# A change to a kernel

A Trainium2 kernel in raw Bass. Each change is traced through the code before it is run; then its result is given, and at the end why.

## The inputs

From the reference program:

~~~python
D_MODEL = 1024
BATCH = 1
SEQ = 1024
DEPTH = 1
D_MIX = D_MODEL
D_RWKV = D_MIX // 2
D_CONV = D_MIX - D_RWKV
HEAD_DIM = 64
N_RWKV_HEADS = D_RWKV // HEAD_DIM
N_CONV_GROUPS = D_CONV // HEAD_DIM
W_LORA = 32
A_LORA = 32
V_LORA = 32
G_LORA = 96
CONV_WIDTH = 31
FFN_CONV_WIDTH = 3
D_FF = 2816
GLU_COLS = 2 * D_CONV
RWKV_COLS = 3 * D_RWKV + W_LORA + A_LORA + G_LORA
COLS_FIRST = GLU_COLS + RWKV_COLS
COLS_REST = COLS_FIRST + V_LORA
RMS_EPS = 1e-6
LN_EPS = 1e-5
GN_EPS = 64e-5
CHUNK = 64
N_META = 16
PAD = CHUNK - N_META
A_KDIM = 128
A_HEADS = D_MODEL // A_KDIM
A_FDIM = A_HEADS * A_KDIM
A_WIDTH = D_MODEL // 2
A_VDIM = A_WIDTH // A_HEADS
POOL_WINDOWS = (2, 4, 8, 16)
B_GROUPS = 4
B_WIDTH = D_MODEL // 2
B_GDIM = B_WIDTH // B_GROUPS
N_BRANCH = 2
SPLITS = (A_FDIM, 2 * A_FDIM, 2 * A_FDIM + A_WIDTH, 2 * A_FDIM + 2 * A_WIDTH,
          2 * A_FDIM + 2 * A_WIDTH + B_WIDTH, 2 * A_FDIM + 2 * A_WIDTH + B_WIDTH + D_MODEL)
CONV_W = 3
EPS = 1e-6
def setup_inputs(seed=0):
    out = dict(first_inputs(seed))
    for name, value in second_inputs(seed + 1).items():
        if name != "x":
            out[name + "_2"] = value
    return out
def setup_inputs(seed=0):
    import zlib
    import numpy as np
    out = dict(_drawn_inputs(seed))
    spreads = {}
    factors = {'decay_up': 3.453,
     'lnx_b': 8.0,
     'cconv_b': 4.359,
     'cln_b': 8.0,
     'ffn_conv_b': 6.46,
     'meta_tokens_2': 4.113,
     'lb_logits_2': 3.359,
     'norm1_g_2': 2.817,
     'b_f_2': 8.0,
     'head_norm_g_2': 5.998,
     'conv_b_2': 64.0,
     'pool_scale_2': 2.812,
     'norm2_g_2': 8.0}
    for name, (base, spread) in spreads.items():
        noise = np.random.default_rng([zlib.crc32(name.encode()), seed]).standard_normal(out[name].shape)
        drawn = base * np.exp(spread * noise) if base else spread * noise
        out[name] = __import__('jax').numpy.asarray(drawn.astype(out[name].dtype))
    for name, factor in factors.items():
        out[name] = (out[name] * factor).astype(out[name].dtype)
    return out
~~~

## The kernel

This version passes the check below. Parts that the changes do not touch are left out, as marked.

~~~python
import itertools
from collections import namedtuple
from contextlib import ExitStack
import concourse.bass as bass
from concourse import mybir
import numpy as np
ALU = mybir.AluOpType
ACT = mybir.ActivationFunctionType
AX = mybir.AxisListType
F32 = mybir.dt.float32
F32R = mybir.dt.float32r
P = 128
T = 1024
D = 1024
KD = D // P
NT = T // P
META = 16
T2 = T + META
T2P = T2 + META
SPAN = -(-T // 3)
SPAN_AT = [0, SPAN, T - SPAN]
THIRD = -(-T2 // 6) * 2
THIRDS = [(0, THIRD), (THIRD, THIRD), (2 * THIRD, T2 - 2 * THIRD)]
# ... lines 24 to 39 left out
def param_rows():
    pieces, first, row = [], {}, 0
    for name, rows in PARAMS:
        first[name] = row
# ... lines 44 to 52 left out
def shape_constants():
# ... lines 54 to 72 left out
    at, first = 0, {}
    for name, a in out.items():
        first[name] = (at, a.shape[1])
        at += a.shape[1]
    return np.ascontiguousarray(np.concatenate(list(out.values()), axis=1).astype(np.float32)), first
# ... lines 78 to 84 stand in the diff
        eng.wait_ge(self.sem, (j + 1) * self.turn + self.next)
        eng.sem_inc(self.sem, n)
        self.next = (self.next + n) % self.turn
    def by(self, instruction, name):
        assert self.names[self.next] == name, (self.names[self.next], name)
# ... lines 90 to 96 stand in the diff
MIXED = 196064
TOKENS = 196576
SLOT = 183168
# ... lines 100 to 105 left out
LOW = 3584
WOUT_SMALL = 17920
class Scope:
    used = []
    def __init__(self, nc, tag, side="left", at=None):
        self.nc, self.tag, self.side, self.at, self.ctx = nc, tag, side, at, ExitStack()
# ... lines 112 to 115 left out
    def sb(self, name, shape, dt=F32):
        if self.at is None:
            return self.ctx.enter_context(self.nc.sbuf_tensor(f"{self.tag}_{name}", shape, dt, side=self.side))
        first = -(-self.at // 128) * 128 if dt == F32R else -(-self.at // 32) * 32
        self.at = first + 4 * int(np.prod(shape[1:]))
        return self.nc.alloc_sbuf_tensor_at(f"{self.tag}_{name}", shape, dt, offset=first)
    def ps(self, name, shape, dt=F32):
        return self.ctx.enter_context(self.nc.psum_tensor(f"{self.tag}_{name}", shape, dt))
# ... lines 124 to 127 left out
    def block(self):
# ... lines 129 to 145 left out
def run(nc, tag, *stages):
    with Scope(nc, tag) as s:
        block = s.block()
# ... lines 149 to 169 left out
    at, n = CONST_AT[name]
    return consts[:, at:at + n]
def first_norm(nc, ins, consts, table, ident, turned, x_src, gain, hi, lo, col_mu, col_landed, following):
    with Scope(nc, "norm1", at=TOKENS1) as s:
# ... lines 174 to 183 left out
        eps_ready, sums_ready, std_ready, rstd_ready, normed_ready = (
            s.sem(n) for n in ("eps_ready", "sums_ready", "std_ready", "rstd_ready", "normed_ready"))
        turned_ready, hi_ready, lo_ready, rows_turned, table_ready = (
            s.sem(n) for n in ("turned_ready", "hi_ready", "lo_ready", "rows_turned", "table_ready"))
        row_bank = turned[0][:, 0:ROW_TILES, :]
        def columns(i):
# ... lines 190 to 293 left out
        self.raw = s.sb("w_raw", [P, KD, P])
        self.spare = spare.sb("w_raw_spare", [P, KD, P])
        self.hi = s.sb("w_hi", [P, 2, KD, P], F32R)
        self.lo = s.sb("w_lo", [P, 2, KD, P], F32R)
        self.landed = [s.sem(f"w_landed{e}") for e in range(2)]
        self.hi_ready = s.sem("w_hi_ready")
        self.lo_ready = projected.lo_ready
        self.product_ready = projected.product_ready
# ... lines 302 to 305 left out
    def load(self, sp, n, slot, src, first=False):
# ... lines 307 to 311 left out
    def split_hi(self, nc, act, n, turn, slot, m=P, first=False):
# ... lines 313 to 317 left out
    def split_lo(self, eng, tensor_tensor, n, slot, m=P):
        eng.wait_ge(self.hi_ready, n + 1)
        tensor_tensor(self.lo[:, slot, :, 0:m], self.raw_of(n, m),
                                self.hi[:, slot, :, 0:m], ALU.subtract).then_inc(self.lo_ready, 1)
# ... lines 322 to 333 left out
    order = [("low", 0, 64), ("low", 1, 96)] + [("rkv", n, P) for n in (4, 5, 6, 7, 0, 1, 2, 3, 8, 9, 10, 11)]
# ... lines 335 to 346 left out
        def cols(c0, n=P):
# ... lines 348 to 423 left out
            def split_lo(n):
                st.split_lo(dve, nc.vector.tensor_tensor, n, n % 2, rows(n))
# ... lines 426 to 478 left out
RAWS = 3
EARLY = 4
# ... lines 481 to 495 left out
QUARTERS = T // QTOK
BLOCKS = PAIRS * QTOK // C1
ADMIT = ["decay0", "iclr0", "decay1", "iclr1", "sum", "kkx0", "kkx1"]
def quarter_pieces():
    order = [(n, 0) for n in ADMIT] + [("lba0", 0), ("lba1", 0)]
    for i in range(QUARTERS):
        more, back = i + 1 < QUARTERS, i > 0
# ... lines 503 to 516 left out
    def at(offset, name, dt=F32R):
        return Scope(nc, "wout1", at=offset).sb(name, [P, D], dt)
    raw = [at(offset, f"raw{e}", F32) for e, offset in enumerate(WOUT1_SLOTS[2 * EARLY:])]
    places = [(WOUT1_SLOTS[2 * n], WOUT1_SLOTS[2 * n + 1]) for n in range(EARLY)]
# ... lines 521 to 525 left out
    place = quarter_pieces()
# ... lines 527 to 548 left out
        lba, xt, lm1, xx, lm0, kk, tt = (at(slots[n]).sb(name, shape) for n, (name, shape) in enumerate((
            ("lba", inner), ("xt", inner), ("lm1", inner), ("xx", inner), ("lm0", inner), ("kk", rows), ("tt", inner))))
        late = at(HIDDEN1 + 3 * 4 * P)
# ... lines 552 to 576 left out
        consts_landed, ups_landed, run_landed, expand_landed, made, low_ready = (
            s.sem(n) for n in ("consts_landed", "ups_landed", "run_landed", "expand_landed", "made", "low_ready"))
# ... lines 579 to 1562 left out
def project_and_norm(nc, tag, w, hi, lo, x, ident, gain, x_src, following, post_gain=None, x_dst=None,
                     meta_src=None, early=None, first_sum=None, mixed=None):
    c0 = META if meta_src is not None else 0
    tile_at = [0, 1, NT, 4, 2, 5, 3, 6, 7] if meta_src is not None else [0, 1, 4, 2, 5, 3, 6, 7]
    tiles = len(tile_at)
    order = WOUT1_ORDER if early else list(range(KD))
    done = EARLY if early else 0
    with Scope(nc, tag, at=WOUT1_REST if early else STAGE) as s:
        if mixed:
# ... lines 1572 to 1574 left out
            raw = [raws.sb(f"raw{e}", [P, D]) for e in range(RAWS)]
            normed = Scope(nc, tag, at=WOUT2_NORMED).sb("normed", [P, 2, D])
            s.at = WOUT2_REST
        else:
            w_hi, w_lo = ([t[order.index(k)][:] for k in range(KD)] for t in (early.w_hi, early.w_lo))
            raw = early.raw
# ... lines 1581 to 1602 left out
        product_ready, x_ready, normed_ready, turned_ready, hi_ready, lo_ready = (
            s.sem(n) for n in ("product_ready", "x_ready", "normed_ready", "turned_ready", "hi_ready", "lo_ready"))
# ... lines 1605 to 1612 left out
        def columns(n):
# ... lines 1614 to 1619 left out
        def turned_of(n):
            return turned[(n + tiles) % 2] if mixed else ([turned[0]] * (tiles - 2) + following.late_turned)[n]
# ... lines 1622 to 1630 left out
        def sync(sp):
# ... lines 1632 to 1643 left out
            sp.dma_start(gains[:], gain.broadcast_to((P, D))).then_inc(gains_landed, 16)
            if post_gain is not None:
                sp.dma_start(post_gains[:], post_gain.broadcast_to((P, D))).then_inc(gains_landed, 16)
# ... lines 1647 to 1651 left out
            else:
                sp.dma_start(x[:, 2:NT, :], x_src[:, 2:NT, :]).then_inc(x_landed, 16)
# ... lines 1654 to 1663 stand in the diff
            for n in range(done, KD):
                k = order[n]
                if mixed and n == 1:
                    pool.wait_ge(mixed.w_lo_ready, KD - 2)
                elif mixed and WOUT2_AFTER[n]:
                    pool.wait_ge(mixed.product_ready, WOUT2_AFTER[n])
                pool.wait_ge(w_hi_ready, n + 1 - done)
                nc.gpsimd.tensor_tensor(w_lo[k], raw[n % RAWS][:], w_hi[k], ALU.subtract).then_inc(w_lo_ready, 1)
# ... lines 1672 to 1681 left out
        def tensor(pe):
# ... lines 1683 to 1690 left out
            def turn(i):
# ... lines 1692 to 1700 left out
                    pe.wait_ge(following.summed_sem, following.summed(tile_at[summed_tile], "T2"))
# ... lines 1702 to 1721 left out
            for i in range(2, tiles):
                if mixed or i > 2:
                    pe.wait_ge(psum_free, i - (1 if mixed else 2))
                for n, k in enumerate(order):
# ... lines 1726 to 1729 left out
                    if i >= 3 and n == KD - 1:
                        turn(i - 1)
                    mm = product(i, k)
                mm.then_inc(product_ready, 1)
            pe.wait_ge(lo_ready, tiles - 2)
            pe.wait_ge(psum_free, tiles - 1)
# ... lines 1736 to 1742 stand in the diff
            def statistics(i, src, scratch, col, sums_sem, std_sem):
                m = rows(i)
                nc.scalar.activation(scratch, src, ACT.Square, accum_out=sums[0:m, col:col + 1]).then_inc(
# ... lines 1746 to 1749 left out
            def split(i):
                act.wait_ge(turned_ready, i + 1)
                nc.scalar.activation(hi[:, :, columns(i)], turned_of(i)[:, :, 0:rows(i)], ACT.Copy).then_inc(
# ... lines 1753 to 1780 left out
        def vector(dve):
# ... lines 1782 to 1801 left out
            for i in range(tiles):
# ... lines 1803 to 1816 left out
                else:
                    dve.wait_ge(product_ready, i + 1)
                    vec.tensor_tensor(tokens(i), flat, tokens(i), ALU.add).then_inc(x_ready, 1)
# ... lines 1820 to 1827 stand in the diff
                vec.scalar_tensor_tensor(normed[0:m, i % 2, :], tokens(i), inv[0:m, 2 * i:2 * i + 1], gains[0:m, :],
                                         ALU.mult, ALU.mult).then_inc(normed_ready, 1)
                if i == 2:
                    split(1)
                if before == 4:
# ... lines 1833 to 1846 stand in the diff
def feed_forward(nc, tag, ins, table, ident, hi, lo, f, second, post_gain, out_dst, x_src=None, gain=None, meta_src=None,
                 new_hi=None, new_lo=None, join=None, following=None):
# ... lines 1849 to 1853 left out
    c0 = META if second else 0
    ctx = 2 if second else 0
    func = ACT.Silu if second else ACT.Gelu_apprx_tanh
    half = KD // 2
    DOWN = [f"down{t}" for t in range(2 * NT)]
    CHUNKS = [DOWN[0:4], DOWN[4:8], DOWN[8:12], DOWN[12:16]]
    act_names = ["dhi", "x", "hi_P7", "hid_hi", "hi_P3", "hi_P4", "c11", "hi_P2", "hi_P1", "hi_P6", "convg", "gelu", "hi_P5"]
    pool_names = ["dlo", "lo_P7", "lo_P3", "lo_P4", "lo_P2", "S1", "S3", "lo_P1", "S2", "S4", "lo_P6", "lo_P5"]
    dve_names = ["hid", "u2", "hid_lo"] + CHUNKS[0] + ["u3", "c22"] + CHUNKS[1] + ["c12", "down8", "tapga", "down9",
# ... lines 1863 to 1868 left out
    pe_names = ["P1", "P6", "P5", "P2"] + CHUNKS[0] + ["P7"] + CHUNKS[1] + ["P3"] + CHUNKS[2] + ["P4"] + CHUNKS[3]
    with Scope(nc, tag, at=STAGE if second else STAGE1) as s:
        slot = Scope(nc, tag, at=SLOT)
        low = Scope(nc, tag, at=LOW)
        r03 = slot.sb("r03", [P, 2, half, P])
        w03 = [slot.sb(f"w03{n}", [P, 2, half, P], F32R) for n in ("h", "l")]
        w12 = [low.sb(f"w12{n}", [P, 2, half, P], F32R) for n in ("h", "l")]
# ... lines 1876 to 1882 stand in the diff
        hid_at = s.at
        hid_hi, hid_lo = (s.sb(n, [P, 2, T], F32R) for n in ("hid_hi", "hid_lo"))
        y = s.sb("y", [P, 3 * SPAN] if second else [P, 2, T])
        ug, uu = s.sb("ug", [P, ctx + T]), s.sb("uu", [P, T])
# ... lines 1887 to 1889 left out
        R11, R12, R21, R22 = r03[:, 0], r03[:, 1], r12[:, 0], r12[:, 1]
# ... lines 1891 to 1896 left out
        b12, b22 = ((hi[:, k0:k0 + half, last_half], lo[:, k0:k0 + half, last_half]) for k0 in (0, half))
# ... lines 1898 to 1906 left out
        accs = [acc[:, n, :] for n in range(3 if second else 4)] + [out[1][:, 1, :]]
        def tile_rows(ap):
# ... lines 1909 to 1929 stand in the diff
        turned = [o[:, 0:2, :].rearrange("p a b -> p (a b)").rearrange("p (f m) -> p f m", f=KD) for o in out]
        tail = Scope(nc, tag, at=t_at + 4 * D)
        post_gains, xs = tail.sb("post_gains", [P, D])[:], tail.sb("xs", [P, 2, D])
# ... lines 1933 to 1936 left out
        tail = Scope(nc, tag, at=LOW)
        gains, meta = tail.sb("gains", [P, D])[:], tail.sb("meta", [P, D])[0:META, :]
        spare = ug[:, 0:D]
        normed = y
# ... lines 1941 to 1946 stand in the diff
        G = Made(s.sem("pool_made"), pool_names)
        plain_hi, plain_lo, plain_up, plain_y, plain_tap, plain_g, plain_hid, plain_hid_hi, plain_hid_lo = (
            s.sem(n) for n in ("plain_hi", "plain_lo", "plain_up", "plain_y", "plain_tap", "plain_g", "plain_hid",
                               "plain_hid_hi", "plain_hid_lo"))
        t_step, t_hi_ready, t_pool_lo, t_dve_lo = (s.sem(n) for n in ("t_step", "t_hi_ready", "t_pool_lo", "t_dve_lo"))
        last_hid, last_hid_hi, last_hid_lo = (s.sem(n) for n in ("last_hid", "last_hid_hi", "last_hid_lo"))
        last_hi_ready, last_lo_ready, eps_ready, post_gains_landed, product_ready = (
            s.sem(n) for n in ("last_hi_ready", "last_lo_ready", "eps_ready", "post_gains_landed", "product_ready"))
# ... lines 1955 to 1958 left out
        else:
            drained, stored, x_ready, lo_ready = join.drained, join.stored, join.x_ready, join.lo_ready
            meta_landed, gains_landed, sums_ready, std_ready, inv_ready = (
                s.sem(n) for n in ("meta_landed", "gains_landed", "sums_ready", "std_ready", "inv_ready"))
            normed_ready, turned_ready, hi_ready = (s.sem(n) for n in ("normed_ready", "turned_ready", "hi_ready"))
            xs_landed = [s.sem(f"xs_landed{e}") for e in range(2)]
# ... lines 1965 to 1971 stand in the diff
                turn(2 * h + 4, 0, True)
            for g in range(ALONE + 1, groups):
                turn(g, g % 2, False, last=g == LAST)
# ... lines 1975 to 1987 left out
            sp.dma_start(r12_flat, down[g * P:(g + 1) * P, :]).then_inc(last_landed, 16)
        def first_load(sp):
# ... lines 1990 to 1996 stand in the diff
            def turn(g, par, has_down, first=False, last=False):
                j = turn_of(g)
                if first:
                    sp.wait_ge(plain_up, 2)
                    load_down(sp, 0)
                if has_down:
                    G.wait(sp, j, "dlo")
                    sp.sem_inc(cleared, 1)
                    load_down(sp, g)
                if not last:
# ... lines 2007 to 2015 left out
                    if not (isinstance(g, int) and g + 2 > LAST):
                        G.wait(sp, j, "lo_P6")
                        sp.sem_inc(cleared, 1)
                        load_block(sp, g + 2, "11")
            sp.wait_ge(plain_lo, 1)
            load_block(sp, 1, "11")
            load_block(sp, 1, "12")
            sp.wait_ge(plain_lo, 2)
            load_block(sp, 1, "21")
            load_block(sp, 1, "22")
            G.wait(sp, 0, "lo_P6")
            load_block(sp, 2, "11")
            turns(sp, turn)
            j = turn_of(LAST)
            G.wait(sp, j, "lo_P3")
            if following is not None:
                following.first_load(sp)
            G.wait(sp, j, "lo_P4")
# ... lines 2034 to 2055 left out
                    sp.dma_start(xs[:, i % 2, :], x_src[:, i + 2, :]).then_inc(xs_landed[i % 2], 16)
        def plain_operands(n):
# ... lines 2058 to 2074 stand in the diff
            return SUM_STEPS.index((t, name)) + 1
        def t_part(t, name, part):
            return BLOCKS[name][0][:, part, :, (t - 4) * P:(t - 3) * P]
        def t_raw_of(t, name):
            return t_raw[t][BLOCKS[name][1]]
        def t_split_hi(act, t, name):
            act.wait_ge(t_step, summed(t, name))
            nc.scalar.activation(t_part(t, name, 0), t_raw_of(t, name), ACT.Copy).then_inc(t_hi_ready, 1)
        def t_split_lo(eng, tensor_tensor, t, name, sem):
            eng.wait_ge(t_hi_ready, HI_ORDER.index((t, name)) + 1)
# ... lines 2085 to 2097 stand in the diff
            cols = slice(c0 + (t - 4) * P, c0 + (t - 3) * P)
# ... lines 2099 to 2105 stand in the diff
                    "T1": (t1, t1, l11, ALU.subtract, "T1a"), "T2": (t2, b22, t1, ALU.subtract, "T1"),
                    "T4a": (t4, h21, t2, ALU.subtract, "T2"), "T4": (t4, t4, l21, ALU.add, "T4a")}
            for name in names:
# ... lines 2109 to 2114 stand in the diff
        emitted = []
        def gpsimd(pool):
            tt = nc.gpsimd.tensor_tensor
            def split_lo(j, name, slot_, raw, back=0):
                A.wait(pool, j, f"hi_{name}")
                G.by(tt(slots[slot_][1], raw, slots[slot_][0], ALU.subtract), f"lo_{name}")
            def next_group(g, j):
                split_lo(j, "P2", 3, R12)
                pool.wait_ge(landed["21"], (g + 2) * 16)
                pool.wait_ge(landed["22"], (g + 2) * 16)
                G.by(tt(S1, R21, R22, ALU.add), "S1")
                pool.wait_ge(landed["11"], (g + 2) * 16)
                G.wait(pool, j, "S1")
                G.by(tt(R21, R11, R21, ALU.subtract), "S3")
                split_lo(j, "P1", 0, R11)
                G.wait(pool, j, "lo_P1")
                G.by(tt(R11, S1, R11, ALU.subtract), "S2")
                G.wait(pool, j, "S2")
                G.by(tt(R12, R12, R11, ALU.subtract), "S4")
            def turn(g, par, has_down, first=False, last=False):
# ... lines 2135 to 2141 left out
                split_lo(j, "P3", 1, R12)
                split_lo(j, "P4", 2, R22)
                if last:
                    return
                next_group(g, j)
# ... lines 2147 to 2160 stand in the diff
                if n % 2:
                    tt(last_w[n][:, 1, :], r12_flat, last_w[n][:, 0, :], ALU.subtract).then_inc(last_lo_ready, 1)
                else:
                    tt(last_w[n][:, 1, :].rearrange("p (a b) -> p a b", a=2), d_raw,
                       last_w[n][:, 0, :].rearrange("p (a b) -> p a b", a=2), ALU.subtract).then_inc(last_lo_ready, 1)
        def plain_pieces(e):
            if second and e == 0:
                return [(out[0][:, b, 0:SPAN + 2], META - 2 + t0, SPAN + 2) for b, t0 in enumerate(SPAN_AT)]
            return [(out[e][:, h, :], c0 + 512 * h, 512) for h in range(2)]
        def plain_product(e, outs):
            w = plain_operands(e)[0]
            for k in range(KD):
                for part, (a, b) in enumerate(((w[0], hi), (w[0], lo), (w[1], hi))):
                    for o, first, n in outs:
# ... lines 2175 to 2185 stand in the diff
                for k in range(half):
                    for part, (a, x) in enumerate(((w[0], b[0]), (w[0], b[1]), (w[1], b[0]))):
                        for n, o in enumerate(outs):
                            rhs = x[:, k, :] if columns is None else x[:, columns[0] + k, columns[1][n]]
# ... lines 2190 to 2205 left out
            def turn(g, par, has_down, first=False, last=False):
# ... lines 2207 to 2274 left out
            def turn_tile(n):
                pe.wait_ge(normed_ready, n + 1)
                if n >= 2:
                    pe.wait_ge(lo_ready, n - 1)
                m = new_rows(n)
                src = normed[:, (n + 1) % 2, :] if n else meta
                for i in range(KD):
# ... lines 2282 to 2296 stand in the diff
            for k in range(4):
                pe.wait_ge(last_lo_ready, k + 1)
# ... lines 2299 to 2302 left out
                for i in range(2):
                    if k == 0 and second and i:
                        A.wait(pe, j, "c11")
# ... lines 2306 to 2320 left out
            pe.wait_ge(lo_ready, 4)
            following.first_dense(pe)
            turn_tile(NT - 1)
            pe.wait_ge(lo_ready, 7)
            following.second_dense(pe)
            turn_tile(NT)
            following.rest_of_second(pe)
        def plain_split_hi(act, n):
# ... lines 2329 to 2335 stand in the diff
            plain_split_hi(act, 0)
        def scalar(act):
# ... lines 2338 to 2340 left out
            def statistics(n, src, scratch, col, sums_sem, std_sem):
                m = src.shape[0]
                activation(scratch, src, ACT.Square, accum_out=sums[0:m, col:col + 1]).then_inc(sums_sem, 1)
# ... lines 2344 to 2356 left out
            def plain_conv(n):
                act.wait_ge(plain_up, n + 1)
                g, e = n // 2, n % 2
                if second:
                    if g:
                        act.wait_ge(plain_hid, g)
                    dst, src = y3, out[0][:, :, 2:SPAN + 2]
                else:
                    if g:
                        act.wait_ge(plain_hid_lo, g)
                    dst, src = y[:, e, :], flat[e]
                activation(dst, src, ACT.Identity, scale=column(g, taps + 2 * wide, e), bias=column(g, bias, e)).then_inc(
                    plain_y, 1)
            def plain_activate(g):
                act.wait_ge(plain_tap, 2 * g + 1)
                activated = y[:, 0:3 * SPAN] if second else y[:, 0, :]
# ... lines 2373 to 2380 stand in the diff
                    act.wait_ge(last_landed, 16 * (n // 2 + 1))
                    src = r12_flat
                else:
                    act.wait_ge(d_landed, 16 * (LAST - 2 + n // 2))
                    src = d_raw
                dst = last_w[n][:, 0, :]
                activation(dst if n % 2 else dst.rearrange("p (a b) -> p a b", a=2), src, ACT.Copy).then_inc(
                    last_hi_ready, 1)
            def turn(g, par, has_down, first=False, last=False):
# ... lines 2390 to 2411 left out
                M.wait(act, j, "P6")
                G.wait(act, j, "S4", back=1)
                split_hi("P3", 1, R12)
                M.wait(act, j, "P5")
                act.wait_ge(landed["22"], (g + 1) * 16)
                split_hi("P4", 2, R22)
                if last:
                    last_split(0)
                M.wait(act, j, "P2")
                V.wait(act, j, "tapgb", back=1)
                if second:
                    activation(ug[:, 0:2], flat[0][:, 0:2], ACT.Copy)
                    A.by(activation(ug[:, 2:514].rearrange("p (a b) -> p a b", a=2), a_main, ACT.Copy), "c11")
                else:
                    A.by(activation(ug[:, 0:512], a_main, ACT.Copy), "c11")
                if last:
                    A.skip(act, j, 3)
                    last_split(1)
                else:
                    act.wait_ge(landed["12"], (g + 2) * 16)
                    split_hi("P2", 3, R12)
                    act.wait_ge(landed["11"], (g + 2) * 16)
# ... lines 2434 to 2445 left out
                if last:
                    A.skip(act, j, 1)
                    M.wait(act, j, "P7")
                    last_split(2)
                else:
                    G.wait(act, j, "S1")
                    M.wait(act, j, "P4")
                    split_hi("P5", 2, S1)
                if not second:
                    V.wait(act, j, "c21")
# ... lines 2456 to 2487 stand in the diff
            if not second:
                act.wait_ge(meta_landed, 16)
                V.wait(act, j, "tapgb")
                statistics(0, meta, ug[0:META, 0:D], 0, sums_ready, std_ready)
# ... lines 2492 to 2516 left out
        def vector(dve):
# ... lines 2518 to 2536 left out
            def normalise(n):
# ... lines 2538 to 2541 left out
                src, dst = (f[:, n - 1, :], normed[:, (n + 1) % 2, 0:D]) if n else (meta, meta)
# ... lines 2543 to 2549 left out
            def plain_taps(n):
                g, e = n // 2, n % 2
                if second and e:
                    return
                dve.wait_ge(plain_y, g + 1 if second else n + 1)
                for back, at in ((1, taps + wide), (2, taps)):
                    if second:
                        last = vec.scalar_tensor_tensor(y3, out[0][:, :, 2 - back:2 - back + SPAN], column(g, at, e), y3,
                                                        ALU.mult, ALU.add)
                    else:
                        last = vec.scalar_tensor_tensor(y[:, e, back:T], flat[e][:, 0:T - back], column(g, at, e),
                                                        y[:, e, back:T], ALU.mult, ALU.add)
                    if back == 1:
                        last.then_inc(plain_first, 1)
                        dve.wait_ge(plain_first, g + 1 if second else n + 1)
                last.then_inc(plain_tap, 1)
            plain_first = s.sem("plain_first")
            def plain_hidden(g):
                dve.wait_ge(plain_g, g + 1)
                if second:
                    dve.wait_ge(plain_up, 2 * g + 2)
                    if g:
                        dve.wait_ge(plain_hid_lo, g)
                    at = SPAN_AT[2]
                    vec.tensor_tensor(staged[:, 0:at], flat[1][:, 0:at], y[:, 0:at], ALU.mult)
                    vec.tensor_tensor(staged[:, at:T], flat[1][:, at:T], y[:, 2 * SPAN:3 * SPAN], ALU.mult).then_inc(
                        plain_hid, 1)
                    dve.wait_ge(plain_hid, g + 1)
                    dve.sem_inc(plain_tap, 1)
                else:
                    dve.wait_ge(plain_tap, 2 * g + 2)
                    vec.tensor_tensor(staged, staged, y[:, 0, :], ALU.mult).then_inc(plain_hid, 1)
            def plain_hidden_lo(g):
                dve.wait_ge(plain_hid_hi, g + 1)
                vec.tensor_tensor(hid_lo[:, g % 2, :], staged, hid_hi[:, g % 2, :].bitcast(F32), ALU.subtract).then_inc(
                    plain_hid_lo, 1)
# ... lines 2586 to 2588 left out
            def turn(g, par, has_down, first=False, last=False):
# ... lines 2590 to 2607 left out
                else:
                    A.wait(dve, j, "gelu", back=1)
                    V.wait(dve, j, "c21" if second else "tapub", back=1)
                    V.by(vec.tensor_tensor(staged, staged, y0, ALU.mult), "hid")
                M.wait(dve, j, "P6")
                A.wait(dve, j, "x")
                late = ug[:, ctx + 512:ctx + T]
                V.by(vec.tensor_tensor(late, bank_b, xbuf, ALU.add), "u2")
                if first:
                    V.skip(dve, j, 1)
                else:
                    A.wait(dve, j, "hid_hi")
# ... lines 2620 to 2623 left out
                M.wait(dve, j, "P7")
# ... lines 2625 to 2654 left out
            V.start(dve)
            V.skip(dve, 0, len(dve_names))
# ... lines 2657 to 2667 stand in the diff
            V.wait(dve, j, "c21" if second else "tapub")
            vec.tensor_tensor(staged, staged, y0, ALU.mult).then_inc(last_hid, 1)
# ... lines 2670 to 2673 left out
            vec.tensor_tensor(hid20[1][:, 1, :], staged, hid20[1][:, 0, :].bitcast(F32), ALU.subtract).then_inc(
# ... lines 2675 to 2725 left out
    first = 3 * len(FIRST_BLOCKS) + 3 * u + sum(s < u for s in LONGER)
# ... lines 2727 to 2729 left out
def mixer_pieces():
    order = []
# ... lines 2732 to 2735 left out
    for u in range(H * UNITS):
        dense = pieces_of_slot(u)
# ... lines 2738 to 2750 left out
def mixer2(nc, ins, consts, table, ident, hi, lo, proj, oa, ob, join, branch):
    w = ins["w_in_2"][0]
    place = mixer_pieces()
    slots = H * UNITS
    tail_pieces = range(pieces_of_slot(slots)[0], 3 * CHUNKS2)
    def piece(block, b):
# ... lines 2757 to 2759 left out
        raw = slot.sb("raw", [P, KD, P])
        kt = s.sb("kt", [P, 2, 2, P])
        S = s.sb("S", [P, 2, N])
# ... lines 2763 to 2765 left out
        s.at = STAGE + 4 * D
# ... lines 2767 to 2781 left out
        at = [0]
# ... lines 2783 to 2791 left out
        at[0] = 0
# ... lines 2793 to 2803 left out
        hi_ready, lo_ready, head_active, og_active = (
            s.sem(n) for n in ("hi_ready", "lo_ready", "head_active", "og_active"))
# ... lines 2806 to 3322 left out
            def dense(p):
                dense_piece(pe, p)
# ... lines 3325 to 3472 left out
    def at(offset, name, shape, dt=F32):
        return Scope(nc, "branch", at=offset).sb(name, shape, dt)
    raw = [at(a, f"raw{e}", [P, KD, P]) for e, a in enumerate((108544, 182528))]
# ... lines 3476 to 3483 left out
    raw, w_hi, w_lo, gates, oa, ob = buffers
# ... lines 3485 to 3488 left out
        s.sem(n) for n in ("o_hi_ready", "o_lo_ready", "w_hi_ready", "w_lo_ready"))
    product_ready, gated, mixed, mix_hi_ready, mix_lo_ready = (
        s.sem(n) for n in ("product_ready", "gated", "mixed", "mix_hi_ready", "mix_lo_ready"))
    split = [(oa[0][:, k, :], oa[1][:, k, :], oa_full[:, k, :]) for k in range(4)]
    pieces = [(c, m, bank) for bank, (c, m) in enumerate(THIRDS)]
# ... lines 3494 to 3540 left out
        for hi, _, full in split:
# ... lines 3542 to 3555 left out
        for n, (hi, lo, full) in enumerate(split):
# ... lines 3557 to 3585 left out
        first = [blk1.sb(n, [P, KD, T], F32R) for n in ("hi", "lo")]
        second = [blk2.sb(n, [P, KD, T2P], F32R)[:, :, 0:T2] for n in ("hi", "lo")]
# ... lines 3588 to 3603 left out
            hi = g.sb("hi", [P, KD, T], F32R)
# ... lines 3605 to 3617 left out
    hi, lo = second
# ... lines 3619 to 3633 left out
    hi, lo = second
# ... lines 3635 to 3659 left out
~~~

## The check

Each version is built for the chip and then run in the instruction-level simulator with its race detector on. The run must end, and the outputs must be finite and agree with the reference within bounds. A version can fail by a data race, a semaphore race, a deadlock, NaN or inf, wrong values, a read of memory that it has not written, or a refusal by the build. The simulator fills memory that was never written with NaN and refuses most reads of bytes that still belong to an earlier tile.

## Change 1, to the kernel above

~~~diff
--- before.py
+++ after.py
@@ -78,7 +78,10 @@
 CONSTS, CONST_AT = shape_constants()
 class Made:
     def __init__(self, sem, names):
-        self.sem, self.names, self.turn, self.next = sem, list(names), len(names), 0
+        self.sem, self.names, self.before, self.turn, self.next = sem, list(names), list(names), len(names), 0
+    def order(self, names):
+        assert sorted(names) == sorted(self.names)
+        self.before, self.names = self.names, list(names)
     def start(self, eng):
         eng.sem_inc(self.sem, self.turn)
     def skip(self, eng, j, n):
@@ -90,7 +93,8 @@
         self.next = (self.next + 1) % self.turn
         instruction.then_inc(self.sem, 1)
     def wait(self, eng, j, name, back=0):
-        eng.wait_ge(self.sem, (j + 1 - back) * self.turn + self.names.index(name) + 1)
+        names = self.before if back else self.names
+        eng.wait_ge(self.sem, (j + 1 - back) * self.turn + names.index(name) + 1)
 FEATURES = 18944
 STAGE1 = FEATURES + 2 * KD * T * 4
 STAGE = FEATURES + 2 * KD * T2P * 4
@@ -1654,10 +1658,13 @@
             following.first_load(sp)
             if x_dst is not None:
                 for i in range(NT):
+                    if i == NT - 1:
+                        following.second_load(sp)
                     sp.wait_ge(x_ready, i + 1)
                     sp.dma_start(x_dst[:, tile_at[i], :], x[:, tile_at[i], :]).then_inc(stored[i], 16)
-            sp.wait_ge(product_ready, tiles)
-            following.second_load(sp)
+            else:
+                sp.wait_ge(product_ready, tiles - 1)
+                following.second_load(sp)
             for sem in stored:
                 sp.wait_ge(sem, 16)
         def gpsimd(pool):
@@ -1736,7 +1743,7 @@
             following.first_dense(pe)
             turn(tiles - 1)
             pe.wait_ge(psum_free, tiles)
-            pe.wait_ge(lo_ready, tiles - 2)
+            pe.wait_ge(lo_ready, tiles - 1)
             following.second_dense(pe)
             pe.wait_ge(lo_ready, tiles)
         def scalar(act):
@@ -1820,8 +1827,6 @@
                 before = tile_at[i - 1] if 0 < i < tiles - 1 else None
                 if before in (4, 5):
                     following.token_sums(dve, before, turned_of(i - 1), ("T1a", "T3a"))
-                if i == tiles - 1:
-                    following.token_sums(dve, 5, turned_of(i), ("T4a", "T4"))
                 inverse(i, 2 * i, std_ready, inv_ready)
                 if i >= 2:
                     dve.wait_ge(turned_ready, i - 1)
@@ -1833,14 +1838,12 @@
                     following.token_sums(dve, 4, turned_of(i - 1), ("T1", "T2", "T3", "T4a", "T4"))
                 if before == 5:
                     following.token_sums(dve, 5, turned_of(i - 1), ("T1", "T2", "T3"))
+            dve.wait_ge(normed_ready, tiles)
             following.token_sums(dve, 6, turned_of(tiles - 2), ("T1a", "T3a", "T1"))
             split(tiles - 1)
+            following.token_sums(dve, 5, None, ("T4a",))
             following.token_sums(dve, 6, turned_of(tiles - 2), ("T2",))
             following.token_sums(dve, 7, turned_of(tiles - 1), ("T1a", "T3a", "T1", "T2"))
-            for t in (6, 7):
-                following.token_sums(dve, t, turned_of(tiles + t - 8), ("T3",))
-            for t in (6, 7):
-                following.token_sums(dve, t, turned_of(tiles + t - 8), ("T4a", "T4"))
             if zeroed is not None:
                 dve.wait_ge(zeroed, NT)
     return Stage(sync, gpsimd, tensor, scalar, vector), FirstWout(first_hi)
@@ -1876,7 +1879,7 @@
         r12 = low.sb("r12", [P, 2, half, P])
         S1_at = low.at
         S1 = low.sb("S1", [P, half, P])[:]
-        low_at = (LOW, S1_at - 4 * 2 * half * P, S1_at)
+        low_at = (LOW, S1_at)
         assert low.at <= FEATURES and slot.at <= MIXED
         t_at = s.at
         T4, T2_, T1, T3 = (s.sb(n, [P, 2, half, 512], F32R) for n in ("T4", "T2", "T1", "T3"))
@@ -1909,21 +1912,24 @@
             return ap.rearrange("p (k m) -> p k m", k=half)
         def place(name, at):
             return tile_rows(Scope(nc, tag, at=at).sb(name, [P, 512])[:])
-        w_at, r_at, s_at = low_at
+        w_at, s_at = low_at
         places = [place(f"t_place{n}", hid_at + 2048 * n) for n in range(8)]
-        low_places = [place(f"t_low{n}", a) for n, a in enumerate((r_at, r_at + 2048, s_at, w_at, w_at + 2048, w_at + 4096))]
+        w_places = [place(f"t_low{n}", w_at + 2048 * n) for n in range(4)]
+        s_place = place("t_s", s_at)
+        ug_places, uu_places = ([tile_rows(t[:, 512 * n:512 * n + 512]) for n in range(2)] for t in (ug, uu))
+        if second:
+            assert s.at + 2048 <= SLOT
+            meta_places = [place(f"t_meta{n}", STAGE + 4 * D + 2048 * n) for n in range(2)]
+            t_raw = {4: w_places[0:2] + [meta_places[0], s_place],
+                     5: w_places[2:4] + [meta_places[1], place("t_spare", s.at)],
+                     6: places[2:4] + places[6:8], 7: places[0:2] + [ug_places[1], ug_places[0]]}
+        else:
+            y_places = [tile_rows(y[:, 1, 512 * n:512 * n + 512]) for n in range(2)]
+            t_raw = {4: w_places[0:2] + [places[0], s_place], 5: places[2:4] + [places[1], uu_places[0]],
+                     6: [ug_places[0], y_places[1], uu_places[1], places[6]],
+                     7: [ug_places[1], y_places[0], places[7], places[2]]}
         late_turned = [] if second else [acc[:, b:b + 2, :].rearrange("p a b -> p (a b)").rearrange("p (k m) -> p k m", k=KD)
                                          for b in (2, 0)]
-        ug_place = tile_rows(ug[:, 0:512])
-        t_raw = {4: low_places[0:2] + [place("t_meta", STAGE + 4 * D) if second else places[0], low_places[2]],
-                 5: low_places[3:6] + [places[1]]}
-        if second:
-            t_raw[6] = places[2:6]
-            t_raw[7] = places[6:8] + [places[0], ug_place]
-        else:
-            y_places = [tile_rows(y[:, 1, 512 * n:512 * n + 512]) for n in (1, 0)]
-            for t in (6, 7):
-                t_raw[t] = [places[t - 4], y_places[t - 6]] + places[2 * t - 8:2 * t - 6]
         y3 = y[:, 0:3 * SPAN].rearrange("p (a b) -> p a b", a=3) if second else None
         a_main = flat[0][:, 2:1022].rearrange("p (a b) -> p a b", a=2)[:, :, 0:256] if second else bank_a
         sums_at = [acc[:, 0:2, :], out[0][:, 0:2, :], out[1][:, 0:2, :]] if second else [acc[:, 0:2, :], acc[:, 2:4, :]]
@@ -1941,6 +1947,8 @@
         landed = {n: s.sem(f"landed{n}") for n in ("11", "12", "21", "22")}
         d_landed, last_landed, cleared, first_hi_ready = (
             s.sem(n) for n in ("d_landed", "last_landed", "cleared", "first_hi_ready"))
+        act_first = act_names[0:7] + ["hi_P1", "hi_P2", "hi_P6", "hi_P5"] + [n for n in act_names[7:] if n[:2] != "hi"]
+        pool_first = pool_names[0:4] + ["lo_P1", "S1", "S3", "S2", "lo_P2", "lo_P6", "lo_P5", "S4"]
         A = Made(s.sem("scalar_made"), act_names)
         V = Made(s.sem("vector_made"), dve_names)
         M = Made(s.sem("tensor_made"), pe_names)
@@ -1965,7 +1973,13 @@
         LAST = groups - 1
         ALONE = groups - 4
         def turns(eng, turn):
+            for made, first_names, names in ((A, act_first, act_names), (G, pool_first, pool_names),
+                                             (M, pe_names, pe_names), (V, dve_names, dve_names)):
+                made.order(first_names)
+                made.order(names)
             turn(1, 1, True, first=True)
+            A.order(act_names)
+            G.order(pool_names)
             turn(2, 0, True)
             with eng.Fori(0, (ALONE - 2) // 2) as h:
                 turn(2 * h + 3, 1, True)
@@ -1990,7 +2004,6 @@
             load_block(sp, 0, "11")
             load_block(sp, 0, "12")
         def second_load(sp):
-            sp.wait_ge(t_pool_lo, 2)
             load_block(sp, 0, "21")
             load_block(sp, 0, "22")
         def sync(sp):
@@ -2058,17 +2071,19 @@
             return (w12, r12) if n % 2 else (w03, r03)
         def plain_split_lo(pool, n):
             pool.wait_ge(plain_hi, n + 1)
+            if n:
+                pool.wait_ge(t_step, summed(5, "T4a"))
             w, raw = plain_operands(n)
             nc.gpsimd.tensor_tensor(w[1][:], raw[:], w[0][:], ALU.subtract).then_inc(plain_lo, 1)
         def first_lo(pool):
             plain_split_lo(pool, 0)
         SUM_STEPS = [(4, "T1a"), (4, "T3a"), (4, "T1"), (4, "T2"), (4, "T3"), (4, "T4a"), (4, "T4"),
-                     (5, "T1a"), (5, "T3a"), (5, "T1"), (5, "T2"), (5, "T3"), (5, "T4a"), (5, "T4"),
-                     (6, "T1a"), (6, "T3a"), (6, "T1"), (6, "T2"), (7, "T1a"), (7, "T3a"), (7, "T1"), (7, "T2"),
-                     (6, "T3"), (7, "T3"), (6, "T4a"), (6, "T4"), (7, "T4a"), (7, "T4")]
-        HI_ORDER = [(4, "T2"), (4, "T1"), (4, "T3"), (5, "T2"), (5, "T1"), (5, "T3"), (4, "T4"), (5, "T4"),
-                    (6, "T2"), (6, "T1"), (7, "T2"), (7, "T1"), (6, "T3"), (7, "T3"), (6, "T4"), (7, "T4")]
-        POOL_LO = HI_ORDER[0:8]
+                     (5, "T1a"), (5, "T3a"), (5, "T1"), (5, "T2"), (5, "T3"), (6, "T1a"), (6, "T3a"), (6, "T1"),
+                     (5, "T4a"), (6, "T2"), (7, "T1a"), (7, "T3a"), (7, "T1"), (7, "T2"),
+                     (5, "T4"), (6, "T3"), (7, "T3"), (6, "T4a"), (6, "T4"), (7, "T4a"), (7, "T4")]
+        HI_ORDER = [(4, "T2"), (4, "T1"), (5, "T2"), (5, "T1"), (4, "T3"), (5, "T3"), (6, "T2"), (6, "T1"), (4, "T4"),
+                    (7, "T2"), (7, "T1"), (5, "T4"), (6, "T3"), (7, "T3"), (6, "T4"), (7, "T4")]
+        POOL_LO = HI_ORDER[0:6] + [(4, "T4"), (5, "T4")]
         DVE_LO = [(6, "T2"), (6, "T1"), (7, "T2"), (7, "T1"), (6, "T3"), (7, "T3"), (6, "T4"), (7, "T4")]
         BLOCKS = {"T1": (T1, 0), "T2": (T2_, 1), "T3": (T3, 2), "T4": (T4, 3)}
         def summed(t, name):
@@ -2085,13 +2100,15 @@
             tensor_tensor(t_part(t, name, 1), t_raw_of(t, name), t_part(t, name, 0).bitcast(F32), ALU.subtract).then_inc(
                 sem, 1)
         def wait_block(pe, name):
-            pe.wait_ge(t_pool_lo, POOL_LO.index((5, name)) + 1)
+            pe.wait_ge(t_pool_lo, max(POOL_LO.index((t, name)) for t in (4, 5)) + 1)
             pe.wait_ge(t_dve_lo, DVE_LO.index((7, name)) + 1)
         def early_hi(act, t):
-            for name in ("T2", "T1", "T3"):
+            for name in ("T2", "T1"):
                 t_split_hi(act, t, name)
+            if t == 5:
+                plain_split_hi(act, 1)
         def early_lo(pool):
-            for t, name in POOL_LO[0:6]:
+            for t, name in POOL_LO[0:4]:
                 t_split_lo(pool, nc.gpsimd.tensor_tensor, t, name, t_pool_lo)
         def token_sums(dve, t, src, names):
             vec = nc.vector
@@ -2099,7 +2116,7 @@
             late_cols = slice(c0 + t * P, c0 + (t + 1) * P)
             h11, l11, h21, l21 = (x[:, k:k + half, cols].bitcast(F32) for k in (0, half) for x in (hi, lo))
             h12, l12 = (x[:, 0:half, late_cols].bitcast(F32) for x in (hi, lo))
-            b12, b22 = src[:, 0:half, :], src[:, half:KD, :]
+            b12, b22 = (None, None) if src is None else (src[:, 0:half, :], src[:, half:KD, :])
             t1, t2, t3, t4 = t_raw[t]
             ways = {"T3a": (t3, b22, h12, ALU.subtract, None), "T3": (t3, t3, l12, ALU.subtract, "T3a"),
                     "T1a": (t1, b12, h11, ALU.subtract, None),
@@ -2109,6 +2126,8 @@
                 dst, a, b, op, after = ways[name]
                 if after:
                     dve.wait_ge(t_step, summed(t, after))
+                if (t, name) == (7, "T4a") and not second:
+                    dve.wait_ge(t_pool_lo, 4)
                 vec.tensor_tensor(dst, a, b, op).then_inc(t_step, 1)
                 emitted.append((t, name))
                 assert emitted == SUM_STEPS[:len(emitted)]
@@ -2147,14 +2166,25 @@
                 split_lo(j, "P6", 1, R11)
                 split_lo(j, "P5", 2, S1)
             plain_split_lo(pool, 1)
-            for t, name in POOL_LO[6:]:
+            for t, name in POOL_LO[4:7]:
                 t_split_lo(pool, tt, t, name, t_pool_lo)
+            pool.wait_ge(t_pool_lo, 7)
+            G.order(pool_first)
             G.start(pool)
             G.skip(pool, 0, 4)
-            pool.wait_ge(t_pool_lo, len(POOL_LO))
-            next_group(0, 0)
+            split_lo(0, "P1", 0, R11)
+            for block in ("21", "22", "11"):
+                pool.wait_ge(landed[block], 2 * 16)
+            G.by(tt(S1, R21, R22, ALU.add), "S1")
+            G.wait(pool, 0, "S1")
+            G.by(tt(R21, R11, R21, ALU.subtract), "S3")
+            G.by(tt(R11, S1, R11, ALU.subtract), "S2")
+            split_lo(0, "P2", 3, R12)
+            t_split_lo(pool, tt, 5, "T4", t_pool_lo)
             split_lo(0, "P6", 1, R11)
             split_lo(0, "P5", 2, S1)
+            G.wait(pool, 0, "lo_P2")
+            G.by(tt(R12, R12, R11, ALU.subtract), "S4")
             turns(pool, turn)
             for n in range(4):
                 pool.wait_ge(last_hi_ready, n + 1)
@@ -2175,11 +2205,24 @@
                         mm = nc.tensor.matmul(o, a[:, k // half, k % half, :], b[:, k, first:first + n],
                                               start=k == 0 and part == 0, stop=k == KD - 1 and part == 2)
             return mm
+        def dense(pe, n):
+            if second:
+                o, first, columns = plain_pieces(0)[min(n, 2)]
+                late = columns - P
+                piece = (o, first, columns) if n < 2 else (o[:, 0:late], first, late) if n == 2 else (
+                    o[:, late:columns], first + late, P)
+            else:
+                at, columns = ((0, 512), (512, 256), (768, 128), (896, 128))[n]
+                piece = (out[0][:, at // 512, at % 512:at % 512 + columns], c0 + at, columns)
+            return plain_product(0, [piece])
         def first_dense(pe):
             pe.wait_ge(plain_lo, 1)
-            plain_product(0, plain_pieces(0)[0:1])
+            dense(pe, 0)
+            dense(pe, 1)
         def second_dense(pe):
-            plain_product(0, plain_pieces(0)[1:2] if second else [(out[0][:, 1, 0:2 * P], c0 + 4 * P, 2 * P)])
+            if second:
+                pe.wait_ge(t_step, summed(6, "T1a"))
+            dense(pe, 2)
         def tensor(pe):
             def block_product(slot_, b, outs, fresh, columns=None):
                 w = slots[slot_]
@@ -2282,15 +2325,11 @@
                     mm = nc.tensor.transpose(turned[(n + 1) % 2][:, i, 0:m], src[0:m, i * P:(i + 1) * P], ident[0:m, 0:m])
                 mm.then_inc(turned_ready, 1)
             M.start(pe)
-            for n in range(2):
-                if n:
-                    pe.wait_ge(plain_lo, 2)
-                if second:
-                    pe.wait_ge(t_step, summed(7 if n else 6, "T2"))
-                pieces = plain_pieces(n % 2)
-                if n == 0:
-                    pieces = pieces[2:] if second else [(out[0][:, 1, 2 * P:4 * P], c0 + 6 * P, 2 * P)]
-                plain_product(n % 2, pieces).then_inc(plain_up, 1)
+            dense(pe, 3).then_inc(plain_up, 1)
+            pe.wait_ge(plain_lo, 2)
+            if second:
+                pe.wait_ge(t_step, summed(7, "T1a"))
+            plain_product(1, plain_pieces(1)).then_inc(plain_up, 1)
             M.skip(pe, 0, len(pe_names))
             turns(pe, turn)
             j = turn_of(LAST)
@@ -2329,7 +2368,7 @@
             for name in (("21", "22") if n % 2 else ("11", "12")):
                 act.wait_ge(landed[name], 16 * (n // 2 + 1))
             if n:
-                act.wait_ge(t_pool_lo, 6)
+                act.wait_ge(t_pool_lo, 2)
             w, raw = plain_operands(n)
             nc.scalar.activation(w[0][:], raw[:], ACT.Copy).then_inc(plain_hi, 1)
         def first_hi(act):
@@ -2373,8 +2412,10 @@
                 activation(activated, activated, func).then_inc(plain_g, 1)
             def plain_hidden_hi(g):
                 act.wait_ge(plain_hid, g + 1)
-                act.wait_ge(t_pool_lo, len(POOL_LO))
-                act.wait_ge(t_dve_lo, len(DVE_LO))
+                act.wait_ge(t_pool_lo, 6)
+                if second:
+                    act.wait_ge(t_dve_lo, 4)
+                    act.wait_ge(t_step, summed(7, "T4a"))
                 activation(hid_hi[:, g % 2, :], staged, ACT.Copy).then_inc(plain_hid_hi, 1)
             def last_split(n):
                 if n % 2:
@@ -2456,32 +2497,36 @@
                     V.wait(act, j, "hid_lo")
                     A.by(activation(staged, uu[:], ACT.Identity, scale=column(g, taps + 2 * wide, 1),
                                     bias=column(g, bias, 1)), "convu")
-            plain_split_hi(act, 1)
+            for t, name in HI_ORDER[4:6]:
+                t_split_hi(act, t, name)
+            for t, name in HI_ORDER[6:8]:
+                t_split_hi(act, t, name)
             act.wait_ge(t_pool_lo, 6)
-            for t, name in HI_ORDER[6:10]:
+            t_split_hi(act, 4, "T4")
+            plain_conv(0)
+            for t, name in HI_ORDER[9:11]:
                 t_split_hi(act, t, name)
-            plain_conv(0)
-            for t, name in HI_ORDER[10:13]:
-                t_split_hi(act, t, name)
+            A.order(act_first)
+            G.order(pool_first)
             A.start(act)
             A.skip(act, 0, 7)
-            for name, slot_, raw, block in (("P2", 3, R12, "12"), ("P1", 0, R11, "11")):
+            for name, slot_, raw, block in (("P1", 0, R11, "11"), ("P2", 3, R12, "12")):
                 act.wait_ge(landed[block], 2 * 16)
                 act.wait_ge(plain_up, 1)
                 A.by(activation(slots[slot_][0], raw, ACT.Copy), f"hi_{name}")
-            for t, name in HI_ORDER[13:]:
+            plain_activate(0)
+            for t, name in HI_ORDER[11:14]:
                 t_split_hi(act, t, name)
-            plain_activate(0)
             if not second:
                 plain_conv(1)
             G.wait(act, 0, "S2")
             act.wait_ge(plain_up, 2)
             A.by(activation(slots[1][0], R11, ACT.Copy), "hi_P6")
-            A.skip(act, 0, 2)
             A.by(activation(slots[2][0], S1, ACT.Copy), "hi_P5")
+            A.skip(act, 0, 2 if second else 3)
             plain_hidden_hi(0)
-            if not second:
-                A.skip(act, 0, 1)
+            for t, name in HI_ORDER[14:]:
+                t_split_hi(act, t, name)
             turns(act, turn)
             act.wait_ge(eps_ready, 1)
             j = turn_of(LAST)
@@ -2657,11 +2702,19 @@
             for t, name in DVE_LO[0:4]:
                 t_split_lo(dve, vec.tensor_tensor, t, name, t_dve_lo)
             plain_taps(0)
+            token_sums(dve, 5, None, ("T4",))
+            for t in (6, 7):
+                token_sums(dve, t, None, ("T3",))
+            plain_taps(1)
+            if not second:
+                plain_hidden(0)
+            for t in (6, 7):
+                token_sums(dve, t, None, ("T4a", "T4"))
+            if second:
+                plain_hidden(0)
+            plain_hidden_lo(0)
             for t, name in DVE_LO[4:]:
                 t_split_lo(dve, vec.tensor_tensor, t, name, t_dve_lo)
-            plain_taps(1)
-            plain_hidden(0)
-            plain_hidden_lo(0)
             turns(dve, turn)
             j = turn_of(LAST)
             A.wait(dve, j, "gelu")
~~~

### Trace

1. The diff, hunk by hunk:
 - `Made` gains `before` and `order`, and `wait(back=...)` indexes `before`.
 - `project_and_norm.sync`: `second_load` now comes before the last store, or after `tiles - 1` products.
 - PE: `lo_ready` becomes `tiles - 1` before `second_dense`.
 - DVE: token sums are moved and some are left to the next stage; a `normed_ready` wait is added.
 - `low_at`, `t_raw` and the places are remapped over w12, S1, ug, uu, y and hid.
 - `act_first` and `pool_first` give the prologue its own name order; `turns` resets the orders.
 - `second_load` loses its `t_pool_lo` wait; `plain_split_lo` gains a `t_step` wait.
 - `SUM_STEPS`, `HI_ORDER`, `POOL_LO`, `wait_block`, `early_hi` and `early_lo` are reordered.
 - The Pool prologue is rewritten: P1, S1, S3, S2, P2, P6, P5, S4.
 - PE: a `dense` helper splits the plain products.
 - ACT and DVE prologues are reordered.

2. Can the changed names break increments? Pool calls `G.start` and then `G.skip(pool, 0, 4)`. `pool_first[0:4]` is dlo, lo_P7, lo_P3, lo_P4, so `next` is 4. The `by` calls then run lo_P1, S1, S3, S2, lo_P2, lo_P6, lo_P5, S4, which is `pool_first[4:12]` exactly. With 12 names, `G.start` gives 12 and the skip 16. The values are lo_P1 17, S1 18, S3 19, S2 20, lo_P2 21, lo_P6 22, lo_P5 23, S4 24. The assertion in `by` holds.

3. Does ACT match? `act_first` places hi_P1 at 7, hi_P2 at 8, hi_P6 at 9 and hi_P5 at 10, then convg and gelu (with convu in the first kernel, as its skip of 3 implies). The code issues P1, P2, P6, P5 and then skips 2 or 3, which is consistent.

4. Pool's `A.wait(pool, 0, "hi_P1")` may be traced while A still holds `act_names`. There hi_P1 is index 8 and hi_P2 index 7. The wait for P1 is then one increment later than needed, and it covers hi_P2 also. P6 is index 9 in both lists. For P5 the older index is 12, reached after ACT's skip that follows hi_P5 at once. No cycle arises, and every such wait is late enough, under either trace order.

5. ACT's `G.wait(act, 0, "S2")` follows `G.order(pool_first)`: index 7, value 20, which is S2's own. In `turn(1)`, `G.wait(act, j, "S4", back=1)` uses `before`, which `turns` sets to `pool_first`: index 11, S4's position. After turn 1 `G.order(pool_names)` makes `before` the plain list. This closes.

6. Does the order of S3 and S2 hold? S3 is `tt(R21, R11, R21)`, a read of R11. The next Pool instruction is `tt(R11, S1, R11)`, a write of R11. The last Pool wait is `G.wait(pool, 0, "S1")`, value 18, which covers lo_P1 (17) but not S3 (19). The old `next_group` put `G.wait(pool, j, "lo_P1")` after S3, which covered S3 too. The Trainium skill's GPSIMD page says each core begins its share of the next instruction after finishing its own, so partition by partition the read precedes the write. How the detector treats that pair is not shown, so it remains only a possible fault.

7. Who reuses R11 after the prologue? S4 is now last: `G.by(tt(R12, R12, R11, ALU.subtract), "S4")`, value 24, and it reads R11. It follows lo_P6 (22), lo_P5 (23) and `G.wait(pool, 0, "lo_P2")` (21). In the old order S4 was index 9 of `pool_names`, before lo_P6 at index 10, so a wait for lo_P6 implied S4.

8. The sync prologue still has `G.wait(sp, 0, "lo_P6")` followed by `load_block(sp, 2, "11")`. Block 11 is R11, by `R11, R12, R21, R22 = r03[:, 0], r03[:, 1], ...`, and the ACT code pairs `("P1", 0, R11, "11")`. Which value does the wait carry? With `pool_names` lo_P6 is index 10: 12 + 11 = 23. With `pool_first` it is index 9: 22. Neither reaches 24.

9. Is there another order between S4 and this DMA? The preceding sync lines are `plain_lo` waits for 1 and 2 and loads of group 1. These are older than S4: `plain_lo` 2 is made before `G.start`. The new hunks add no wait in this part of sync. The body of `load_block` is left out, but the printed sites put the release wait before the call, as `G.wait(sp, j, "lo_P6")` does inside `turn`. At value 23 Pool has finished lo_P5 and is only starting S4, so SP may issue a write of R11 while S4 reads it. DMA and Pool have no shared order apart from semaphores.

10. Does any consumer delay save it? ACT waits for S4 with `back=1` later, in turn 1, which guards R12 and not this load. The DMA's start latency could hide the overlap in time, but it is no ordering.

11. Other places. `plain_split_lo(1)` waits for `summed(5, "T4a")`, made by DVE in the previous stage after `split(tiles - 1)`; ACT's `plain_split_hi(act, 1)` waits for `t_pool_lo` 2, from `POOL_LO[0:2]`, whose raws are T2 and T1 of tile 4 in `early_hi`. No loop is visible.

12. `token_sums(dve, 5, None, ("T4",))` and the later T3 and T4 calls use only h, l and t operands, so `None` is never sliced; T3 reads t3 and l12. In the first kernel tile 7's T4a waits for `t_pool_lo` 4, for `places[2]` shared with tile 5's T1 raw, which `POOL_LO[3]` releases.

13. Weighing: names and counts fit, and no deadlock appears. The certain gap is S4's read of R11 against the group 2 load of block 11, released at 22 or 23 while S4 is 24. The S3/S2 pair may point the same way. The forecast is that the race detector reports a data race on R11 in the feed-forward prologue.

Verdict before the run: it fails with a data race (chance of passing: 12 in 100).

### Result

The version failed with a data race.

~~~text
RaceCondition: Single-core race (core 0)
READ(ffn1_y_7142) without proper synchronization with prior op WRITE(ffn1_y_7142) which is DVE instruction #558, but this READ is only synchronized with DVE instructions through #557.
Prior Instruction I-18718 : DVE TensorTensor wait:S[ffn1_plain_tap]>=2 out=[dt.float32@ffn1_y_7142_set+1024:[[2048, 128], [1, 1024]]] in=[dt.float32@ffn1_y_7142_set+1024:[[2048, 128], [1, 1024]], dt.float32@ffn1_y_7142_set:[[2048, 128], [1, 1024]]] op=AluOpType.mult  update:S[ffn1_plain_hid]++1
Current Instruction I-18720 : DVE TensorTensor wait:S[ffn1_t_step]>=17 out=[dt.float32@ffn1_t_place6_7156_set:[[512, 128], [1, 512]]] in=[dt.float32@blk1_hi_50_set+4352:[[8192, 128], [1024, 4], [1, 128]], dt.float32@ffn1_y_7142_set+1536:[[2048, 128], [1, 512]]] op=AluOpType.subtract  update:S[ffn1_t_step]++1
~~~

## Trying a fix

DVE I-18720 is T4a of tile 6 (`t_step` 17 is `summed(6, "T2")`). It reads T2's raw in `y[:, 1, 512:1024]`, over which I-18718, the multiply in `plain_hidden(0)`, has already written. The change moved T4a behind `plain_hidden(0)` when not `second`; ACT's `plain_conv(1)` also fills `y[:, 1, :]` without waiting for T4a, so a wait between the two messaged instructions would leave wrong values. With the T2 raws left in `y`, a repair must put both tiles' T4a before `plain_taps(1)` and hold `plain_conv(1)` for `summed(7, "T4a")`, 27, since tile 7's T2 raw is in `y_places[0]`. Two other releases of a buffer before its last read are mended: SP's load into R11 waits for 23 while S4 is 24, and S2 overwrites R11 without waiting for S3.

~~~diff
--- before.py
+++ after.py
@@ -2037,5 +2037,6 @@
             load_block(sp, 1, "21")
             load_block(sp, 1, "22")
-            G.wait(sp, 0, "lo_P6")
+            G.order(pool_first)
+            G.wait(sp, 0, "S4")
             load_block(sp, 2, "11")
             turns(sp, turn)
@@ -2179,4 +2180,5 @@
             G.wait(pool, 0, "S1")
             G.by(tt(R21, R11, R21, ALU.subtract), "S3")
+            G.wait(pool, 0, "S3")
             G.by(tt(R11, S1, R11, ALU.subtract), "S2")
             split_lo(0, "P2", 3, R12)
@@ -2519,4 +2521,5 @@
                 t_split_hi(act, t, name)
             if not second:
+                act.wait_ge(t_step, summed(7, "T4a"))
                 plain_conv(1)
             G.wait(act, 0, "S2")
@@ -2706,11 +2709,8 @@
             for t in (6, 7):
                 token_sums(dve, t, None, ("T3",))
-            plain_taps(1)
-            if not second:
-                plain_hidden(0)
             for t in (6, 7):
                 token_sums(dve, t, None, ("T4a", "T4"))
-            if second:
-                plain_hidden(0)
+            plain_taps(1)
+            plain_hidden(0)
             plain_hidden_lo(0)
             for t, name in DVE_LO[4:]:
~~~

Both T4a reads now precede every write of `y[:, 1, :]`, and `SUM_STEPS` keeps its order. T4a of tile 7 needs only `t_pool_lo` 4, made early, so ACT's wait closes no cycle. SP's wait becomes 24, reached by the Pool prologue alone, and `turns` resets the name order. The remaining risk is another overlap in the remapped `ug`, `uu` or hid places, whose users in the first turn are partly left out. Chance of passing: 70 in 100.

The patched version failed with a data race.

~~~text
RaceCondition: Single-core race (core 0)
WRITE(ffn2_w12l_21236) without proper synchronization with prior op READ(ffn2_t_low2_21263) which is Pool instruction #788, but this WRITE is only synchronized with Pool instructions through #786.
Prior Instruction I-21620 :  PL TensorTensor wait:S[ffn2_t_hi_ready]>=4 out=[dt.float32r@ffn2_T1_21241_set+2176:[[4096, 128], [512, 4], [1, 128]]] in=[dt.float32@ffn2_t_low2_21263_set:[[512, 128], [1, 512]], dt.float32@ffn2_T1_21241_set+128:[[4096, 128], [512, 4], [1, 128]]] op=AluOpType.subtract  update:S[ffn2_t_pool_lo]++1
Current Instruction I-21623 :  PL TensorTensor wait:S[ffn2_t_step]>=16 out=[dt.float32r@ffn2_w12l_21236_set:[[1024, 128], [1, 1024]]] in=[dt.float32@ffn2_r12_21237_set:[[1024, 128], [1, 1024]], dt.float32r@ffn2_w12h_21235_set:[[1024, 128], [1, 1024]]] op=AluOpType.subtract  update:S[ffn2_plain_lo]++1
~~~

### A second try, on top of the first

The first fault is gone: the message now names `ffn2`, so another one that it hid shows. Pool's I-21620 is `t_split_lo` of tile 5's T1 and reads `t_low2`. With `second`, `t_raw[5]` begins with `w_places[2:4]`, at `w_at + 4096`, which are exactly the 4096 bytes of `w12l`. I-21623 is `plain_split_lo(pool, 1)`, which writes `w12l`. Its new `t_step` 16 covers the DVE's reads, and `plain_hi` 2 covers ACT's, but neither covers Pool's own last lo splits. A repair must wait for `t_pool_lo` 4, made by `early_lo`. The same slip is likely in the first turn: tile 7's T3 and T4 raws lie in `ug`, which "u2" and "c11" overwrite, while `plain_hidden_hi` no longer waits for all of `DVE_LO`. Both get that wait.

~~~diff
--- before.py
+++ after.py
@@ -2075,4 +2075,5 @@
             if n:
                 pool.wait_ge(t_step, summed(5, "T4a"))
+                pool.wait_ge(t_pool_lo, 4)
             w, raw = plain_operands(n)
             nc.gpsimd.tensor_tensor(w[1][:], raw[:], w[0][:], ALU.subtract).then_inc(plain_lo, 1)
@@ -2463,4 +2464,6 @@
                 M.wait(act, j, "P2")
                 V.wait(act, j, "tapgb", back=1)
+                if first:
+                    act.wait_ge(t_dve_lo, len(DVE_LO))
                 if second:
                     activation(ug[:, 0:2], flat[0][:, 0:2], ACT.Copy)
@@ -2716,4 +2719,5 @@
             for t, name in DVE_LO[4:]:
                 t_split_lo(dve, vec.tensor_tensor, t, name, t_dve_lo)
+            dve.wait_ge(t_dve_lo, len(DVE_LO))
             turns(dve, turn)
             j = turn_of(LAST)
~~~

`early_lo` makes four `t_pool_lo` increments before this Pool instruction, so the wait orders both reads of `w12l` ahead of the write and cannot block. All eight `t_dve_lo` increments come before the DVE's turns and need only ACT's splits and `plain_hidden_hi(0)`, all ahead of ACT's turns, so no cycle forms. The first kernel's feed-forward passed its earlier fault; the risk left is another reused place in the second one. Chance of passing: 66 in 100.

The patched version passed the check.

The run confirms that the waits together pass the check; no chip ran the patched version. `t_pool_lo` 4 removes the second fault that the check reports and gives up no part of the change. The first try takes back one part: in the first kernel `plain_taps(1)` and `plain_hidden(0)` again follow T4a. The first try's "needs only `t_pool_lo` 4" is also too short: tile 7's T4a waits for `summed(7, "T2")`, and on the DVE it stands behind `plain_taps(0)`, which needs `plain_y` from ACT's `plain_conv(0)` and so PE's `plain_up`. Those are issued ahead of ACT's new wait, so no cycle forms. The `t_dve_lo` waits, a guess at left-out turn lines, were tested by no run alone; the DVE's stands before the whole turn and may over-order. Its eight increments do not "need only ACT's splits and `plain_hidden_hi(0)`": `plain_taps(0)` between them waits for `plain_y`, which needs PE's `plain_up`.

## Why change 1 failed

A wait for the producer's count orders a read after the sum that made the value; it does not order the read before a later overwrite, and the detector asks for a wait or an explicit drain even between a DVE write and a later DVE read of the same bytes. The Trainium skill's VectorE page likewise says the DRAIN does not make a same-engine read-after-write safe. By the code a chip would compute a wrong T4 too, since conv and taps have replaced T2 by then (not run). The kernel before the change had y places as well, but finished T4a in `project_and_norm`, before the conv.

The second fault has the mirrored rule: here the check also wants Pool's write ordered after Pool's own earlier read of those bytes. Before the change `plain_split_hi(act, 1)` waited for `t_pool_lo` 6, and `plain_split_lo` waits for the `plain_hi` that it makes, so all six early lo splits were covered. The change lowered that 6 to 2, which covers tile 4's two splits and not tile 5's. By the core-by-core order that step 6 names, a chip would probably do this read before this write, as both instructions cover the same 128 partitions; for this pair the added wait then serves the check (not run on a chip).

The trace in hindsight. A data race was reached by a wrong cause. Step 13, "reports a data race on R11", is false: the message names `ffn1_y`. Step 12 came nearest, checking that `None` is never sliced, but did not follow t2 of tile 6 to `y_places[1]`. Step 11 looked at `plain_split_lo(1)` and at the `t_pool_lo` 2 of `plain_split_hi(act, 1)` for loops, and not for the raws of tile 5 in w12, the second fault.

The R11 finding of steps 7 to 9 recounts correctly (lo_P6 at 23 as sync is written, S4 at 24). The patched version does not have it, since SP waits for "S4". No run reported it; it is a likely further fault. Step 9 rested on the left-out `load_block` body.

Step 6 left open how the detector treats a Pool write after a Pool read of the same bytes. The second message shows that it reports such a pair for `w12l`; but S2 itself reads the R11 that it overwrites, and I-21623 does not read the bytes that it writes, so the message does not settle S3/S2, for which the patched version adds a wait.

To carry over. When a change moves a read later, list every writer of that buffer, on every engine and under each alias, that can now come before it; a semaphore for the original producer does not protect the bytes from a later overwrite. When it lowers a wait's count, list the reads that the old count covered.
